# A change to a kernel

A Trainium2 kernel in raw Bass. Each change is traced through the code before it is run; then its result is given, and at the end why.

## The inputs

From the reference program:

~~~python
D_MODEL = 1024
BATCH = 1
SEQ = 256
DEPTH = 1
CHUNK = 64
EPS = 1e-6
NEG_BIG = -1e30
HG_HEADS = 8
HG_DK = 128
HG_DV = 128
HG_QK = HG_HEADS * HG_DK
HG_W = HG_HEADS * HG_DV
ML_HEADS = 4
ML_DQK = 128
ML_DV = 256
ML_CONV = 4
ML_QK = ML_HEADS * ML_DQK
ML_W = ML_HEADS * ML_DV
MB_HEADS = 16
MB_P = 64
MB_GROUPS = 4
MB_N = 128
MB_CONV = 4
MB_W = MB_HEADS * MB_P
MB_CONV_DIM = MB_W + 2 * MB_GROUPS * MB_N
D_FF = 2816
FFN_CONV = 3
N_BRANCH = 3
IN_SPLITS = (HG_QK, HG_QK, HG_W, HG_W,
             2 * ML_QK, ML_W, 2 * ML_HEADS, ML_W,
             MB_W, MB_CONV_DIM, MB_HEADS,
             N_BRANCH * D_MODEL)
N_IN = sum(IN_SPLITS)
DEPTH_2 = 2
GRID_W = 64
CTX_LEN = 256
A_WIDTH = D_MODEL // 4
A_GROUPS = 4
A_GDIM = A_WIDTH // A_GROUPS
CHUNK_2 = 128
B_HEAD_DIM = 64
B_HEADS = (D_MODEL // 2) // B_HEAD_DIM
B_KV_HEADS = B_HEADS // 4
B_WIDTH = B_HEADS * B_HEAD_DIM
WINDOW = 128
BLOCK = 128
C_V_DIM = 64
C_QK_DIM = C_V_DIM // 2
C_HEADS = (D_MODEL // 4) // C_V_DIM
def setup_inputs(seed=0):
    out = dict(first_inputs(seed))
    for name, value in second_inputs(seed + 1).items():
        if name != "x":
            out[name + "_2"] = value
    return out
def setup_inputs(seed=0):
    import zlib
    import numpy as np
    out = dict(_drawn_inputs(seed))
    spreads = {}
    factors = {'hg_norm_g': 3.815,
     'ml_conv_b': 8.0,
     'ml_norm_g': 4.073,
     'mb_conv_b': 4.33,
     'ffn_conv_b': 4.489,
     'b_ada_2': 4.096,
     'norm1_g_2': 8.0,
     'norm2_g_2': 8.0,
     'a_bs_2': 8.0,
     'b_qnorm_2': 8.0,
     'b_knorm_2': 8.0,
     'b_sink_2': 8.0,
     'c_qnorm_2': 8.0,
     'c_knorm_2': 8.0,
     'c_lam_2': 8.0,
     'c_subln_2': 64.0,
     'conv_b_2': 8.0}
    for name, (base, spread) in spreads.items():
        noise = np.random.default_rng([zlib.crc32(name.encode()), seed]).standard_normal(out[name].shape)
        drawn = base * np.exp(spread * noise) if base else spread * noise
        out[name] = jnp.asarray(drawn.astype(out[name].dtype))
    for name, factor in factors.items():
        out[name] = (out[name] * factor).astype(out[name].dtype)
    return out
~~~

## The kernel

This version passes the check below. Parts that the changes do not touch are left out, as marked.

~~~python
from contextlib import ExitStack, contextmanager
import numpy as np
import concourse.bass as bass
from concourse import mybir
F32 = mybir.dt.float32
F32R = mybir.dt.float32r
U8 = mybir.dt.uint8
ALU = mybir.AluOpType
ACT = mybir.ActivationFunctionType
AX = mybir.AxisListType
P = 128
D = 1024
DT = D // P
S = 256
# ... lines 15 to 30 left out
LAYERS = 2
# ... lines 32 to 35 left out
        self.handle, self.base, self.total = handle, 0, 0
# ... lines 37 to 42 left out
    def at(self, n):
        return self.handle, self.base + n
# ... lines 45 to 55 left out
class Core:
    def __init__(self, nc, ctx):
        self.nc, self.ctx, self.signals = nc, ctx, {}
        self.psum = ctx.enter_context(nc.psum_tensor("acc_psum", [P, 8, BANK], F32))
# ... lines 60 to 85 left out
    def wait_loaded(self, eng, c):
        eng.wait_ge(self.loaded[c % RING].handle, 16 * (c // RING + 1))
# ... lines 88 to 108 left out
    def split_low(self, eng, g, by):
# ... lines 110 to 112 left out
        for i, piece in enumerate(self.pieces(c)):
            eng.wait_ge(self.high_ready.handle, 2 * g + i + 1)
# ... lines 115 to 117 left out
    def wait_parts(self, pe, g, k, kt):
        if k in (0, (kt + 1) // 2):
            handle, before = self.low_parts(self.place(g))
            pe.wait_ge(handle, before + (1 if k == 0 else 2))
    def release(self, sp, g, side=None):
        c1 = self.place(g)
        c1 = len(self.stream) - 1 if c1 is None else c1
        for c in range(self.released, c1 + 1):
            if self.stream[c][1]:
                handle, before = self.low_parts(c)
                sp.wait_ge(handle, before + 2)
# ... lines 129 to 134 left out
        at = self.shifted(self.place(g), g, slice(0, kt * n))
# ... lines 136 to 144 left out
        mm = nc.tensor.matmul(out[c:c + 32, :], stationary[:, c:c + 32], moving, start=start, stop=stop, skip_group_check=True,
                              tile_position=(0, c))
# ... lines 147 to 159 left out
class Modulation:
# ... lines 161 to 165 left out
        self.core, self.cond, self.select, self.bias, self.result, self.sums = core, cond, select, bias, result, sums
# ... lines 167 to 169 left out
        core, slot = self.core, self.core.ring[:, c % RING, :].rearrange("p (k n) -> p k n", k=DT)
# ... lines 171 to 182 left out
    def last(self, n):
# ... lines 184 to 193 left out
        core, g = self.core, n // self.TOGETHER
# ... lines 195 to 210 left out
class RowModulation:
    def __init__(self, core, bias, result):
        self.core, self.bias, self.result = core, bias, result
        self.taken = 0
        self.multiplied, self.rows_ready, self.rows_in = (core.sig(n) for n in ("rows_multiplied", "cond_rows_ready", "cond_rows_loaded"))
    def dot(self, dve, n, c):
        core, slot = self.core, self.core.ring[:, c % RING, :].rearrange("p (j k) -> p j k", j=2)
# ... lines 218 to 220 left out
        else:
            dve.wait_ge(self.multiplied.handle, n)
# ... lines 223 to 236 left out
class TokenNorm:
    def __init__(self, core, name, X, H, streams, ident, bank, idle=None, between=(0, 0, 0)):
        self.core, self.X, self.H, self.streams, self.ident, self.bank = core, X, H, streams, ident, bank
# ... lines 240 to 242 left out
        self.squared, self.summed, self.rooted, self.turned, self.spread_out, self.folded = (core.sig(f"{name}_norm_{n}") for n in (
            "squared", "summed", "rooted", "turned", "spread", "folded"))
# ... lines 245 to 248 left out
        self.before = {id(x): x.total for x in [self.squared, self.summed, self.rooted, self.turned, self.spread_out, self.folded]
                       + self.valued + self.highed + self.lowed}
    def at(self, signal, n):
        return signal.handle, self.before[id(signal)] + n
    def square(self, act, p):
        for st in self.owners:
# ... lines 255 to 263 left out
        for st in self.owners:
# ... lines 265 to 267 left out
        core = self.core
# ... lines 269 to 281 left out
        core = self.core
        for k, st in enumerate(self.streams):
# ... lines 284 to 294 left out
        core = self.core
# ... lines 296 to 301 left out
        core, per = self.core, self.n // len(biases)
# ... lines 303 to 307 left out
    def reciprocal(self, dve):
        dve.wait_ge(*self.at(self.rooted, 1))
        self.core.nc.vector.reciprocal(self.tokens, self.tokens).then_inc(*self.turned.one())
    def spread(self, pe):
        core = self.core
        self.fill(1)
        pe.wait_ge(*self.at(self.turned, 1))
# ... lines 315 to 321 left out
    def value(self, dve, t, k=0):
        st = self.streams[k]
# ... lines 324 to 328 left out
        st = self.streams[k]
# ... lines 330 to 337 left out
        st = self.streams[k]
# ... lines 339 to 391 left out
class NormBehind(Hook):
    def __init__(self, norm, written, pairs):
        self.norm, self.written, self.pairs = norm, written, pairs
# ... lines 395 to 397 left out
    def act(self, act, n):
        if n - 1 in self.pairs:
# ... lines 400 to 402 left out
            act.wait_ge(*self.written.at(2 * p + 2))
# ... lines 404 to 407 left out
class ContextAhead(Hook):
# ... lines 409 to 415 left out
    def act(self, act, n):
        if n == 1:
            act.wait_ge(self.norm.core.sig("context_ready").handle, 16)
# ... lines 419 to 437 left out
    def __init__(self, core, i, adaM, pv, rows=None):
        self.core, self.i, self.adaM, self.pv, self.rows = core, i, adaM, pv, rows
# ... lines 440 to 447 left out
        core, nc, pv, lamc, scratch = self.core, self.core.nc, self.pv, self.core.lam, self.core.lam[:, 4:]
# ... lines 449 to 472 left out
class Store(Hook):
    def __init__(self, core, out, X, written):
        self.core, self.out, self.X, self.written, self.stored = core, out, X, written, core.sig("output_stored")
    def sp(self, sp, t):
        sp.wait_ge(*self.written.at(t + 1))
        sp.dma_start(self.out[t * P:(t + 1) * P, :], self.X[:, t, 0:S]).then_inc(*self.stored.dma())
class BranchNorm:
    def __init__(self, core, b, src, gain, gate, roots, per_root, Y):
        self.core, self.b, self.src, self.gain, self.gate, self.roots, self.per, self.Y = core, b, src, gain, gate, roots, per_root, Y
# ... lines 482 to 489 left out
        nc, psum, sq = self.core.nc, self.core.psum, self.core.norm_sq
# ... lines 491 to 505 left out
    def value(self, dve, link, p):
# ... lines 507 to 526 left out
    at, n = {}, 0
    for name, w in items:
        at[name] = (n, w)
# ... lines 530 to 541 left out
CON_AT, CON_N = pack_columns(CONS)
SMALL = [L for L in LEVELS if L <= 16]
LEV_N = (len(SMALL) + 1) * 32
def build(nc, a, out):
    with ExitStack() as ctx:
        core = Core(nc, ctx)
# ... lines 548 to 551 left out
        core.first_gain, core.first_weight = (sb(n, [P, DT])[:, :] for n in ("first_gain", "first_weight"))
        H = tuple(sb(n, [P, DT, 2 * S], F32R) for n in ("h_high", "h_low"))
        core.ones = sb("ones", [P, P])
        core.eps = sb("eps", [P, 4 + LAYERS])
        core.norm_sq = sb("norm_sq", [P, 4, 512])
        core.norm_rt = sb("norm_rt", [P, 2048])
        core.norm_tokens = sb("norm_tokens", [P, 8])
# ... lines 559 to 563 left out
        core.gate_columns = sb("gate_columns", [P, ST, 3, MB_H])
        core.lam = sb("lam", [P, 4 + 64])
# ... lines 566 to 577 left out
        ident = cn("ident")
# ... lines 579 to 611 left out
        with nc.Block() as core.block:
# ... lines 613 to 615 left out
            def _(sp):
# ... lines 617 to 619 left out
                o_, w_ = CON_AT["ident"]
                sp.dma_start(con[:, o_:o_ + w_], a["con"][:, o_:o_ + w_]).then_inc(*sig("identity_ready").dma())
# ... lines 622 to 649 left out
            written = sig("proj_bank_free")
# ... lines 651 to 656 left out
            for i in range(LAYERS):
                last = i == LAYERS - 1
# ... lines 659 to 668 left out
                with arena(f"arena_attention{i}"):
                    joined = attention_layer(core, a, i, X, H, pr, pv, cn, view, ident, small, adaM[i], xnorm,
                                             [written.at(n) for n in (-3, -2)])
                with ExitStack() as held:
# ... lines 673 to 675 left out
                    if last:
                        norm2 = TokenNorm(core, "second", X, H, streams, ident, 6, 7, (3, 3, 7))
                    else:
                        norm2 = TwoNorms(TokenNorm(core, "second", X, H, streams[:1], ident, 6),
                                         TokenNorm(core, "context", X, H, streams[1:], ident, 7), core.eps[:, 0:1])
# ... lines 681 to 683 left out
                    rest = out_projection(core, a, H, T, *joined, residual(2), norm2, core.eps[:, 0:1], side)
                    if last:
                        store = Store(core, out, X, written)
                        hooks = [[store]]
                    else:
# ... lines 689 to 697 stand in the diff
                sp.wait_ge(store.stored.handle, 16 * DT)
def hybrid_block(core, a, X, H, pr, pv, cn, con, view, ident, causal, small, mod, norm2):
    nc, sig, psum = core.nc, core.sig, core.psum
    W8 = DT * S
# ... lines 702 to 728 left out
    at = 0
# ... lines 730 to 739 left out
    done, act_read, dve_read = sig("unit_done"), sig("unit_read_by_act"), sig("unit_read_by_dve")
# ... lines 741 to 782 left out
    def hg_scores(pe, i):
        n, h4 = i // GROUPS, i % GROUPS
        L, bank = levels[n], 3 + i % 4
# ... lines 786 to 792 left out
        for e in range(2):
# ... lines 794 to 797 left out
            for t in range(2):
                for ks, qs, size in hg_squares(L):
                    o_ = (2 * e + t) * 32 if L <= 16 else (2 * e + t) * P + qs
# ... lines 801 to 804 left out
    def hg_queries(dve, n, h4):
        L = levels[n]
# ... lines 807 to 813 left out
        at, by = blocks(q, h4, half, 1), total(half, h4, 0)
# ... lines 815 to 822 left out
        at = blocks(k, h4, half, 0)
# ... lines 824 to 832 left out
        out, ps = (x.rearrange("p (n c) -> p n c", n=4) for x in (
            spare[:, h4 // 2, h4 % 2 * P:(h4 % 2 + 1) * P], psum[:, 3 + i % 4, 0:P]))
        nc.vector.copy_predicated(out, mask, ps).then_inc(*put.one())
    def hg_expand(act, h4):
        act.wait_ge(*put.at(ON_DIAGONAL - GROUPS + h4 + 1))
        for c in range(0, P, 32):
            rows = slice(c, c + 32)
            nc.scalar.activation(hg_attn(h4, rows, rows), hg_diagonals(h4)[rows], ACT.Copy).then_inc(*expanded.one())
    def hg_keep_large(act, i):
        L, h4, ps = levels[i // GROUPS], i % GROUPS, psum[:, 3 + i % 4, :]
# ... lines 843 to 893 left out
    def gate_weights_high(act):
        act.wait_ge(wg_ready.handle, 16)
        nc.scalar.activation(wgh, wg, ACT.Copy).then_inc(*wg_high.one())
# ... lines 897 to 1074 left out
        bank = 5 + j % 2
# ... lines 1076 to 1088 left out
        ins = nc.vector.scalar_tensor_tensor(ytmp, xbc[:, XS + j, :], pr("mb_d", j), psum[:, 5 + j % 2, 0:S], ALU.mult, ALU.add)
# ... lines 1090 to 1092 left out
    with core.phase() as block:
        @block.sync
        def _(sp):
# ... lines 1096 to 1101 left out
            for half in range(2):
                sp.wait_ge(x_ready[half].handle, 16)
            sp.wait_ge(par_ready.handle, 16)
            sp.wait_ge(*ml.low.at(8))
            sp.dma_start(X[:, :, S:2 * S], a["ctx"].rearrange("(k p) t -> p k t", p=P)).then_inc(*sig("context_ready").dma())
            sp.wait_ge(core.sig("constants_ready").handle, 16)
        @block.tensor
        def _(pe):
# ... lines 1110 to 1149 left out
            pe.wait_ge(identity.handle, 16)
            norm1.spread(pe)
            for n in range(UNITS):
                if n == 1:
                    pe.wait_ge(con_ready.handle, 16)
# ... lines 1155 to 1191 left out
        def _(act):
# ... lines 1193 to 1196 left out
            def evict(n):
# ... lines 1198 to 1229 left out
                ins.then_inc(*act_read.one())
# ... lines 1231 to 1244 left out
            for p in range(DT // 2):
                if p % 2 == 0:
                    act.wait_ge(x_ready[p // 2].handle, 16)
# ... lines 1248 to 1251 left out
            for n in range(UNITS + 1):
                if n < UNITS:
                    high(n + 1)
                if n == 0:
                    act.wait_ge(par_ready.handle, 16)
# ... lines 1257 to 1326 left out
        def _(dve):
# ... lines 1328 to 1380 left out
            dve.wait_ge(par_ready.handle, 16)
            norm1.parts(dve)
            for n in range(UNITS + 1):
                if n == 1:
                    dve.wait_ge(con_ready.handle, 16)
                    nc.vector.tensor_reduce(mod.select, cn("ident").rearrange("p (g s) -> p s g", g=4)[:, 0:mod.ROWS, :], AX.X, ALU.add)
# ... lines 1387 to 1453 left out
    core.taken = UNITS
def out_projection(core, a, H, T, operand, order, banks, first_use, residual, norm, eps, side):
    nc, units = core.nc, 4
    acc, free = core.sig("proj_acc_ready"), core.sig("proj_bank_free")
    g0 = core.taken
    core.taken += units
# ... lines 1460 to 1464 left out
    norms = (norm.first, norm.later) if split else (norm,)
    whole = units - 1 if split else units
    bank = lambda i: core.psum[:, banks[i % len(banks)], :]
    with core.phase() as block:
        @block.sync
        def _(sp):
            if side:
                for handle, value in first_use[0]:
                    sp.wait_ge(handle, value)
                sp.dma_start(side.rows[:, :, :].rearrange("p a b -> p (a b)"), a["cond_rows"]).then_inc(*side.rows_in.dma())
            core.release(sp, g0 + units, side)
        @block.tensor
        def _(pe):
            for n in range(whole):
                w = core.parts(g0 + n, DT, UNIT)
                for j in range(2):
                    i = 2 * n + j
                    if i >= len(banks):
                        pe.wait_ge(*free.at(i - len(banks) + 1))
                    else:
                        for handle, value in first_use.get(banks[i], ()):
                            pe.wait_ge(handle, value)
                    for at, k in enumerate(order if i == 0 else range(DT)):
# ... lines 1488 to 1491 left out
                        mm = product(nc, core.psum[:, banks[i % len(banks)], 0:T], [p[:, k, j * P:(j + 1) * P] for p in w],
# ... lines 1493 to 1499 left out
            else:
                n, w = whole, core.parts(g0 + whole, DT, UNIT)
                for s_ in range(2):
                    for j in range(2):
                        i = 2 * n + 2 * s_ + j
                        pe.wait_ge(*free.at(i - len(banks) + 1))
# ... lines 1506 to 1516 left out
        def _(act):
            for n in range(units):
# ... lines 1519 to 1521 left out
                if side and n == 0:
                    act.wait_ge(side.rows_in.handle, 16)
# ... lines 1524 to 1529 left out
            act.wait_ge(*free.at(2 * units))
# ... lines 1531 to 1537 left out
        def _(dve):
# ... lines 1539 to 1547 left out
            if split:
                dve.wait_ge(*acc.at(2 * units + 1))
                residual(2 * units - 2, bank(2 * units), (1,)).then_inc(*free.one())
            norms[0].reciprocal(dve)
    def last_residual(dve):
        dve.wait_ge(*acc.at(0))
        residual(2 * units - 1, bank(2 * units + 1), (1,)).then_inc(*free.one())
    return last_residual, free
def feed_forward(core, tag, X, H, T, norm, cw, cb, lead, residual, up_banks, first_use, done_before, down_banks, hooks, side=None, rest=None):
# ... lines 1557 to 1559 left out
    with (nc.sbuf_tensor(f"u_high{tag}", [P, n, T], F32R) as uh, nc.sbuf_tensor(f"u_low{tag}", [P, n, T], F32R) as ul,
# ... lines 1561 to 1568 left out
        for p, first in enumerate(range(0, FFT, n)):
# ... lines 1570 to 1573 left out
            last = {b: max(i for i in range(tiles) if up_banks[i % len(up_banks)] == b) for b in up_banks}
            first_use = {b: [free.at(last[b] + 1 - tiles)] for b in up_banks}
            down(core, (uh, ul), T, seg == 1, down_banks, first_use, residual, hooks[p], side,
                 ROW_RIDES[f"down{p}"] if side else ())
            written = core.sig("proj_bank_free")
            lastd = {b: max(i for i in range(DT) if down_banks[i % len(down_banks)] == b) for b in down_banks}
            first_use = {b: [written.at(lastd[b] + 1 - DT)] for b in down_banks}
            done_before = core.sig("proj_acc_ready")
def up(core, H, T, first, n_units, lead_tap, conv3, tmp, uh, ul, norm, banks, first_use, done_before, side=None, rides=(), rest=None):
    nc, psum = core.nc, core.psum
# ... lines 1584 to 1594 left out
    with core.phase() as block:
# ... lines 1596 to 1599 left out
        def _(pe):
            for n in range(n_units):
                w = core.parts(g0 + n, DT, UNIT)
                together = norm is not None and n == 0
                if together and split:
                    for j in range(2):
                        for handle, value in first_use.get(banks[j], ()):
                            pe.wait_ge(handle, value)
# ... lines 1608 to 1623 left out
                for a_ in range(2 * DT):
                    k, j = (a_ // 2, a_ % 2) if together else (a_ % DT, a_ // DT)
                    i = 2 * n + j
                    if k == 0 and i >= len(banks):
                        pe.wait_ge(*free.at(i - len(banks) + 1))
                    elif k == 0:
                        for handle, value in first_use.get(banks[i], ()):
                            pe.wait_ge(handle, value)
# ... lines 1632 to 1670 left out
        def _(act):
# ... lines 1672 to 1690 left out
            for n in range(n_units + 1):
# ... lines 1692 to 1701 left out
                if n:
                    act.wait_ge(*prod.at(n))
                    nc.scalar.activation(uh[:, n - 1, :], tmp[:, 2 * ((n - 1) % 2), :], ACT.Copy).then_inc(*hi.one())
# ... lines 1705 to 1710 left out
def down(core, u, T, both, banks, first_use, residual, hooks, side, rides):
    nc, psum = core.nc, core.psum
    acc, free, past, lo = (core.sig(n) for n in ("proj_acc_ready", "proj_bank_free", "proj_first_half_done", "up_low_ready"))
    per = 2 if both else 1
    units = per * DT
# ... lines 1716 to 1724 left out
    with core.phase() as block:
# ... lines 1726 to 1732 left out
        def _(pe):
            for n in range(units):
                t, h = n // per, n % per
                w = core.parts(g0 + n, FFH, P)
                if h == 0 and t >= len(banks):
                    pe.wait_ge(*free.at(t - len(banks) + 1))
                elif h == 0:
                    for handle, value in first_use.get(banks[t], ()):
                        pe.wait_ge(handle, value)
# ... lines 1742 to 1785 left out
def attention_layer(core, a, i, X, H, pr, pv, cn, view, ident, small, adaM, norm, banks_read):
    nc, sig, psum = core.nc, core.sig, core.psum
    last = i == LAYERS - 1
    lam_init = 0.8 - 0.6 * float(np.exp(-0.3 * i))
    NT, NQ = 4, 2 if last else 4
    T = NQ * P
    ORDER = (6, 5, 7, 4, 2, 3, 1, 0)
    if last:
        HU = [(6, 1), (6, 0), (5, 0), (7, 1), (7, 0), (4, 1), (4, 0), (2, 0), (3, 0), (1, 0), (0, 0)]
    else:
        HU = [(6, 1), (5, 1), (6, 0), (5, 0)] + [(u, half) for u in (7, 4, 2, 3, 1, 0) for half in (1, 0)]
    NS = len(HU)
# ... lines 1798 to 1804 left out
    GAP = 3 if last else 2
    B0 = NC + GAP
    units = [("C", t, h) for t in range(NQ) for h in range(4)] + [None] * GAP + [("B", t, h) for t in range(NQ) for h in range(4)]
    U = len(units)
    TURNED = (4, 0, 1, 2, 3)
    def real(u):
        return 0 <= u < U and units[u] is not None
    def rank(u):
        return sum(1 for x in units[:u] if x)
# ... lines 1814 to 1816 left out
    at = 0
    def take(a_, b_):
        nonlocal at
        v_ = view(at, a_, b_)
# ... lines 1821 to 1824 left out
    bv1 = take(NT, 2 * 65).rearrange("p t (h c) -> p t h c", h=2)
    cv = take(NT, 4 * 64)
    ws_t = take(1, 512)[:, 0]
    OB, OC = take(8, 65), take(4, 64)
    ETx = take(4, 512)
    ET = ETx.rearrange("p (u g) k -> p u g k", u=2)
    cols = take(1, 512)[:, 0]
    used = 0
    def columns_of(*shape):
        nonlocal used
        n = int(np.prod(shape))
        v_ = cols[:, used:used + n]
# ... lines 1837 to 1842 left out
    csum, crec, cmix = columns_of(NT, 8), columns_of(NT, 8), columns_of(NT, 4)
    nsink = columns_of(8)
    E = core.norm_rt[:, :].rearrange("p (u g k) -> p u g k", u=2, g=2)
# ... lines 1846 to 1849 left out
    done, act_read, reduced = sig("half_unit_done"), sig("half_unit_read"), sig("squares_reduced")
# ... lines 1851 to 1853 left out
    tu, tu_act, tu_dve = sig("turned"), sig("turned_read_by_act"), sig("turned_read_by_dve")
    scr, mxr, exr, tb, tbc, ov, ovr = (sig(n) for n in (
        "at_scores_ready", "at_max_ready", "at_exp_ready", "at_turned", "at_turned_read", "at_out_ready", "at_out_read"))
    snk, snk_exp = sig("sinks_added"), sig("sinks_exp")
    su, su_read = sig("side_written"), sig("side_read")
# ... lines 1859 to 1863 left out
    def long(u):
        return units[u][1] < 2
    def two_turns(u):
        return units[u][0] == "B" and long(u)
    def turns_before(u):
# ... lines 1869 to 1879 stand in the diff
        sinv = cn("sin_" + kind, t * w, w).rearrange("p (x e f) -> p x e f", x=2, e=2)
        m1 = m[:, 0:n * w].rearrange("p (n w) -> p n w", n=n)
        m2 = m[:, n * w:2 * n * w].rearrange("p (n w) -> p n w", n=n)
        z5, m5 = (v_.rearrange("p n (x e f) -> p n x e f", x=2, e=2) for v_ in (zz, m2))
        nc.vector.tensor_tensor(m1, zz, cosv, ALU.mult)
# ... lines 1885 to 1891 left out
    with core.phase() as block:
# ... lines 1893 to 1899 left out
        def _(pe):
            def scores(u):
                kind, t, h = units[u]
                k0, nk = keys(u)
                bank = 2 + 2 * (u % 2)
                if u >= 2:
                    pe.wait_ge(*exr.at(rank(u - 1)))
# ... lines 1907 to 1914 left out
                for m in range(2):
# ... lines 1916 to 1919 left out
                    mm = nc.tensor.matmul(psum[:, bank + m, 0:nk], TT[r:r + n, jq, t * P:(t + 1) * P],
                                          TT[r:r + n, jk, k0:k0 + nk], start=True, stop=True, tile_position=(r, 0))
                mm.then_inc(*scr.one())
            def turn(u, second):
                kind, t, h = units[u]
# ... lines 1925 to 1968 stand in the diff
                pe.wait_ge(*prep_c.at(1))
                if not last:
                    pe.wait_ge(*final_done.at(1))
                for j in range(4):
                    src = (zcq if j < 2 else zck)[:, :, j % 2 * P:(j % 2 + 1) * P]
                    for t in range(NQ if j < 2 else NT):
                        mm = nc.tensor.transpose(psum[:, 2 + j, t * P:(t + 1) * P], src[:, t, :], ident)
                    mm.then_inc(*tu.one())
            def turn_b(part):
                if part == 0:
                    pe.wait_ge(*prep_b.at(1))
                    pe.wait_ge(*exr.at(NC))
                else:
                    pe.wait_ge(*tbc.at(NC))
                for n in range(4) if part == 0 else (4,):
                    j = TURNED[n]
                    src = (lambda t: zq[:, t, j * P:(j + 1) * P]) if j < 4 else (lambda t: zk[:, t, :])
                    for t in range(NQ if j < 4 else NT):
                        mm = nc.tensor.transpose(psum[:, 2 + n, t * P:(t + 1) * P], src(t), ident)
                    mm.then_inc(*tu.one())
            def side_use(n, tokens):
# ... lines 1990 to 1999 stand in the diff
                    if j == 0:
                        pe.wait_ge(*prep_a.at(1))
                        pe.wait_ge(*ws_in.at(16))
                    for e in range(2):
                        g = 2 * j + e
                        out = psum[:, bank, e * NQ * 64:(e + 1) * NQ * 64].rearrange("p (t c) -> p t c", t=NQ)
                        mm = nc.tensor.matmul(out, wsT[:, g, :], zav[:, 0:NQ, g * 64:(g + 1) * 64], start=True, stop=True,
                                              skip_group_check=True)
                else:
# ... lines 2009 to 2014 left out
                    for t in tokens:
                        mm = nc.tensor.transpose(psum[:, bank, t * P:(t + 1) * P], src[:, t, c:c + P], ident)
# ... lines 2017 to 2034 left out
            for s in range(NS):
# ... lines 2036 to 2038 left out
                if s >= 2:
                    pe.wait_ge(*act_read.at(s - 1))
# ... lines 2041 to 2045 left out
                for a_ in range(2 * DT):
# ... lines 2047 to 2050 left out
                    if e == 0 and x_first:
                        pe.wait_ge(*norm.at(norm.lowed[1 if last else 0], k + 1))
# ... lines 2053 to 2069 left out
        def _(act):
            link = linker(act, sig("act_chain"))
            def evict(s):
# ... lines 2073 to 2098 left out
                ins.then_inc(*act_read.one())
# ... lines 2100 to 2103 left out
            def turned_b(part):
                for n in part:
                    n_ = (NT if n == 0 else NQ) * P
                    act.wait_ge(*tu.at(4 + n + 1))
                    nc.scalar.activation(TT[:, TURNED[n], 0:n_], psum[:, 2 + n, 0:n_], ACT.Copy).then_inc(*tu_act.one())
            def exps(u):
                kind, t, h = units[u]
                nk = keys(u)[1]
                act.wait_ge(*mxr.at(rank(u + 1)))
                if u >= 2:
                    act.wait_ge(*tb.at(turns_before(u - 1)))
                for m in range(2):
                    c = 4 * m + h if kind == "B" else 2 * h + m
                    scale = (ssq if kind == "B" else sscq)[:, t, c:c + 1]
                    ins = nc.scalar.activation(E[:, u % 2, m, 0:nk], psum[:, 2 + 2 * (u % 2) + m, 0:nk], ACT.Exp,
                                               bias=nb[:, 2 * u + m:2 * u + m + 1], scale=scale,
                                               **({} if kind == "B" else {"accum_out": csum[:, t, c:c + 1]}))
                ins.then_inc(*exr.one())
            def copy(u, second):
                nk = keys(u)[1]
                if second and not two_turns(u):
                    return
# ... lines 2126 to 2137 stand in the diff
                    copy(st - 2, 0)
                if real(st - 1):
                    exps(st - 1)
                if real(st - 2):
                    copy(st - 2, 1)
                for t in range(NQ):
# ... lines 2144 to 2146 left out
            def side_read(n):
                what, j = SIDE[n]
                if what == "cat":
                    act.wait_ge(*su.at(n + 1))
                    nc.scalar.activation(H[0][:, j, 0:T], psum[:, side_bank(n), 0:T], ACT.Copy).then_inc(*cat_high.one())
            cat_high = sig("cat_high")
            if last:
# ... lines 2154 to 2163 left out
            for s in range(NS + 1):
                if s >= 1:
                    evict(s - 1)
                if s == slot_c + 3:
                    for j in (0, 2):
                        n_ = (NQ if j < 2 else NT) * P
                        act.wait_ge(*tu.at(j + 1))
                        nc.scalar.activation(TT[:, 5 + j, 0:n_], psum[:, 2 + j, 0:n_], ACT.Copy).then_inc(*tu_act.one())
# ... lines 2172 to 2191 left out
            for st in TAIL:
                step(st)
                if st == TAIL[2]:
# ... lines 2195 to 2197 left out
                    act.wait_ge(*c_done.at(NQ))
# ... lines 2199 to 2203 left out
        def _(dve):
# ... lines 2205 to 2212 left out
            def prepare(s):
# ... lines 2214 to 2218 left out
                dve.wait_ge(*act_read.at(s + 1))
# ... lines 2220 to 2270 left out
            def maxima(u):
                kind, t, h = units[u]
                nk, bank = keys(u)[1], 2 + 2 * (u % 2)
                dve.wait_ge(*scr.at(rank(u + 1)))
# ... lines 2275 to 2287 left out
            def mix(u):
                kind, t, h = units[u]
                nk = keys(u)[1]
                dve.wait_ge(*exr.at(rank(u + 1)))
                r_ = crec[:, t, 2 * h:2 * h + 2]
                link(nc.vector.reciprocal(r_, csum[:, t, 2 * h:2 * h + 2]))
                link(nc.vector.scalar_tensor_tensor(cmix[:, t, h:h + 1], csum[:, t, 2 * h:2 * h + 1], lamc[:, 2:3], r_[:, 1:2],
                                                    ALU.mult, ALU.mult))
                a_ = E[:, u % 2, 0, 0:nk]
                nc.vector.scalar_tensor_tensor(a_, E[:, u % 2, 1, 0:nk], cmix[:, t, h:h + 1], a_, ALU.mult, ALU.add).then_inc(*mixed.one())
            def out(u):
# ... lines 2299 to 2308 stand in the diff
                    (finish_b if kind == "B" else finish_c)(t)
            def add_sinks(t):
                view_ = nb[:, 2 * B0 + 8 * t:2 * B0 + 8 * t + 8].rearrange("p (j g) -> p g j", g=2)
                dve.wait_ge(*mxr.at(NC + 4 * t + 4))
                nc.vector.tensor_tensor(tot[:, t, :].rearrange("p (g j) -> p g j", g=2), view_,
                                        nsink.rearrange("p (g j) -> p g j", g=2), ALU.subtract).then_inc(*snk.one())
            def finish_b(t):
# ... lines 2316 to 2318 left out
                o_ = zq[:, t, :].rearrange("p (h c) -> p h c", h=8)
                link(nc.vector.tensor_tensor(o_, OB[:, :, 0:64], tot[:, t, :].unsqueeze(2).broadcast_to([P, 8, 64]), ALU.mult))
                dve.sem_inc(*b_done.one())
            def finish_c(t):
                d_ = zcq[:, t, :].rearrange("p (h c) -> p h c", h=4)
                sq_ = tmp[:, 0:256].rearrange("p (h c) -> p h c", h=4)
                nc.vector.tensor_tensor(d_, OC, pr(f"subln{i}", 0, 64).unsqueeze(1).broadcast_to([P, 4, 64]), ALU.mult)
                link(nc.vector.tensor_tensor(sq_, OC, OC, ALU.mult))
                link(nc.vector.tensor_reduce(subs[:, t, :], sq_, AX.X, ALU.add))
                dve.sem_inc(*c_done.one())
            def step(st):
                if real(st - 4):
                    out(st - 4)
                if real(st):
# ... lines 2333 to 2335 left out
                for t in range(NQ):
                    if st == B0 + 4 * t + 4:
                        add_sinks(t)
            def side_read(n):
                what, j = SIDE[n]
                if what == "mix":
# ... lines 2342 to 2348 stand in the diff
                if what == "cat":
                    dve.wait_ge(*cat_high.at(n - 1))
                    nc.vector.tensor_tensor(H[1][:, j, 0:T], psum[:, side_bank(n), 0:T], H[0][:, j, 0:T].bitcast(F32), ALU.subtract)\
                        .then_inc(*su_read.one())
            norm.reciprocal(dve)
            nc.vector.memset(bv1[:, :, :, 64:65], 1.0).then_inc(*ones_r.one())
            nc.vector.tensor_scalar(nsink, pr(f"sink{i}", 0, 8), -1.0, None, ALU.mult)
            def parts(k):
                for t in range(DT + 1):
                    if t < DT:
                        norm.value(dve, t, k)
                    if t >= 1:
                        norm.low(dve, t - 1, k)
            if last:
# ... lines 2363 to 2371 left out
            for s in range(NS + 1):
# ... lines 2373 to 2393 left out
                if s == slot_b + (1 if last else 2):
# ... lines 2395 to 2397 left out
            for st in TAIL:
# ... lines 2399 to 2401 left out
                if st == TAIL[4]:
                    dve.wait_ge(*sub_s.at(1))
                    link(nc.vector.reciprocal(subs[:, 0:NQ, :], subs[:, 0:NQ, :]))
                    for j in range(2):
                        cc = zcq[:, 0:NQ, j * P:(j + 1) * P].rearrange("p t (h c) -> p t h c", h=2)
                        nc.vector.tensor_tensor(cc, cc, subs[:, 0:NQ, 2 * j:2 * j + 2].unsqueeze(3).broadcast_to([P, NQ, 2, 64]),
# ... lines 2408 to 2415 stand in the diff
    return joined, order, banks, reads
def constants():
    con = {}
    con["ident"] = np.eye(P, dtype=np.float32)
    s, t = np.meshgrid(np.arange(P), np.arange(P), indexing="ij")
# ... lines 2421 to 2445 left out
def units_of(w, cols=UNIT):
    w = np.asarray(w)
    w = w.reshape(-1, w.shape[-2], w.shape[-1])
    L, K, N = w.shape
# ... lines 2450 to 2515 left out
~~~

## The check

Each version is built for the chip and then run in the instruction-level simulator with its race detector on. The run must end, and the outputs must be finite and agree with the reference within bounds. A version can fail by a data race, a semaphore race, a deadlock, NaN or inf, wrong values, a read of memory that it has not written, or a refusal by the build. The simulator fills memory that was never written with NaN and refuses most reads of bytes that still belong to an earlier tile.

## Change 1, to the kernel above

~~~diff
--- before.py
+++ after.py
@@ -689,9 +689,9 @@
                         xnorm, _ = norms_of(i + 1)
                         hooks = [[], [NormBehind(xnorm, written, {2 * p + 1: p for p in range(4)}), AttentionAhead(core, i + 1, adaM[i + 1], pv, rows)]]
                     feed_forward(core, f"2_{i}", X, H, T, norm2, lambda k, t: pr(f"cw{i}", k * 44 + t), lambda t: pr(f"cb{i}", t), 1, residual(5),
-                                 (2, 3, 4, 5, 0, 1, 7, 6) if last else (0, 1, 2, 3, 4, 5, 7, 6),
-                                 {b: [written.at(n)] for b, n in (((2, -1), (3, 0), (4, -5), (5, -4), (0, -3), (1, -2)) if last else
-                                                                  ((0, -4), (1, -3), (2, -2), (3, -1), (4, 0), (5, 1)))},
+                                 (2, 3, 4, 5, 0, 1, 7, 6) if last else (4, 5, 0, 1, 2, 3, 7, 6),
+                                 {b: [written.at(n)] for b, n in (((2, -5), (3, -4), (4, -3), (5, -2), (0, -1), (1, 0)) if last else
+                                                                  ((4, -4), (5, -3), (0, -2), (1, -1), (2, 0), (3, 1)))},
                                  sig("proj_acc_ready"), (2, 3, 4, 5, 0, 1), hooks, side, rest)
             @core.block.sync
             def _(sp):
@@ -1869,11 +1869,20 @@
         return sum(2 if two_turns(x) else 1 for x in range(u) if units[x])
     def keys(u):
         return (0, 512) if long(u) else (S, S)
+    TURNS = [(u, second) for u in range(U) if units[u] for second in range(2 if two_turns(u) else 1)]
+    def turn_bank(u, second):
+        return 6 if units[u][0] == "C" else (6, 1)[second if two_turns(u) else u % 2]
+    def copies_before(u, second):
+        n = TURNS.index((u, second))
+        same = [m for m in range(n) if turn_bank(*TURNS[m]) == turn_bank(u, second)]
+        return same[-1] + 1 if same else 0
+    def values_at(u):
+        return u % 2 * S
     SIDE = [("mix", 0), ("mix", 1)] + [("cat", j) for j in (0, 1, 6, 7, 2, 3, 4, 5)]
     def side_at(st):
         return range(6, len(SIDE)) if st == TAIL[-1] else [st - TAIL[0] - 3] if 3 <= st - TAIL[0] < 9 else []
     def side_bank(n):
-        return n % 2 if n < 8 else n - 4
+        return 0 if n < 6 else n - 4
     def rope(dve, link, zz, n, w, t, kind, m):
         f = w // 4
         cosv = cn("cos_" + kind, t * w, w).unsqueeze(1).broadcast_to([P, n, w])
@@ -1925,44 +1934,44 @@
                 nk = keys(u)[1]
                 if second and not two_turns(u):
                     return
-                use = turns_before(u) + second
                 if kind == "C":
                     pe.wait_ge(*mixed.at(rank(u + 1)))
                 elif not second:
                     pe.wait_ge(*exr.at(rank(u + 1)))
-                if use:
-                    pe.wait_ge(*tbc.at(use))
+                if copies_before(u, second):
+                    pe.wait_ge(*tbc.at(copies_before(u, second)))
+                elif turn_bank(u, second) == 1:
+                    pe.wait_ge(*act_read.at(NS))
                 if u == B0:
                     pe.wait_ge(*tu_act.at(5))
                 for m in (0,) if kind == "C" else (second,) if long(u) else (0, 1):
                     for kt in range(nk // P):
                         c = kt * P if long(u) else m * S + kt * P
-                        mm = nc.tensor.transpose(psum[:, 6, c:c + P], E[:, u % 2, m, kt * P:(kt + 1) * P], ident)
+                        mm = nc.tensor.transpose(psum[:, turn_bank(u, second), c:c + P], E[:, u % 2, m, kt * P:(kt + 1) * P], ident)
                 mm.then_inc(*tb.one())
             def values(u):
                 kind, t, h = units[u]
                 k0, nk = keys(u)
                 pe.wait_ge(*tbc.at(turns_before(u + 1)))
-                if rank(u):
-                    pe.wait_ge(*ovr.at(rank(u)))
+                if rank(u) > 1:
+                    pe.wait_ge(*ovr.at(rank(u) - 1))
                 if u == B0:
                     pe.wait_ge(*ones_r.at(1))
                 for m in range(2 if kind == "B" else 1):
                     for kt in range(nk // P):
                         if kind == "B":
-                            o_, v_ = psum[:, 7, 65 * m:65 * m + 65], bv1[:, k0 // P + kt, m, :]
+                            o_, v_ = psum[:, 7, values_at(u) + 65 * m:values_at(u) + 65 * m + 65], bv1[:, k0 // P + kt, m, :]
                         else:
-                            o_, v_ = psum[:, 7, 0:64], cv[:, k0 // P + kt, 64 * h:64 * h + 64]
+                            o_, v_ = psum[:, 7, values_at(u):values_at(u) + 64], cv[:, k0 // P + kt, 64 * h:64 * h + 64]
                         mm = column_groups(nc, o_, ET[:, u % 2, m, kt * P:(kt + 1) * P], v_, kt == 0, kt == nk // P - 1)
                 mm.then_inc(*ov.one())
             def first_part(st):
                 if real(st - 2):
                     turn(st - 2, 0)
+                    turn(st - 2, 1)
                 if real(st):
                     scores(st)
             def second_part(st):
-                if real(st - 2):
-                    turn(st - 2, 1)
                 if real(st - 3):
                     values(st - 3)
             def turn_c():
@@ -1990,10 +1999,10 @@
                 what, j = SIDE[n]
                 bank = side_bank(n)
                 if tokens.start == 0:
-                    if n < 2:
+                    if n == 0:
                         pe.wait_ge(*act_read.at(NS))
-                    elif n < 8:
-                        pe.wait_ge(*su_read.at(n - 1))
+                    elif n < 6:
+                        pe.wait_ge(*su_read.at(n))
                     else:
                         pe.wait_ge(*exr.at(rank(U)))
                 if what == "mix":
@@ -2126,12 +2135,13 @@
                 act.wait_ge(*tb.at(turns_before(u) + second + 1))
                 if not second and u >= 2:
                     act.wait_ge(*ov.at(rank(u - 1)))
+                turned = psum[:, turn_bank(u, second), :]
                 if units[u][0] == "C":
-                    ins = nc.scalar.activation(ET[:, u % 2, 0, 0:nk], psum[:, 6, 0:nk], ACT.Copy)
+                    ins = nc.scalar.activation(ET[:, u % 2, 0, 0:nk], turned[:, 0:nk], ACT.Copy)
                 elif long(u):
-                    ins = nc.scalar.activation(ET[:, u % 2, second, :], psum[:, 6, :], ACT.Copy)
+                    ins = nc.scalar.activation(ET[:, u % 2, second, :], turned, ACT.Copy)
                 else:
-                    ins = nc.scalar.activation(ET[:, u % 2, :, 0:nk], psum[:, 6, :].rearrange("p (m k) -> p m k", m=2), ACT.Copy)
+                    ins = nc.scalar.activation(ET[:, u % 2, :, 0:nk], turned.rearrange("p (m k) -> p m k", m=2), ACT.Copy)
                 ins.then_inc(*tbc.one())
             def step(st):
                 if real(st - 2):
@@ -2299,10 +2309,10 @@
                 kind, t, h = units[u]
                 dve.wait_ge(*ov.at(rank(u + 1)))
                 if kind == "B":
-                    ps = psum[:, 7, 0:130].rearrange("p (m c) -> p m c", m=2)
+                    ps = psum[:, 7, values_at(u):values_at(u) + 130].rearrange("p (m c) -> p m c", m=2)
                     nc.vector.tensor_copy(OB[:, h:8:4, :], ps).then_inc(*ovr.one())
                 else:
-                    nc.vector.tensor_scalar(OC[:, h, :], psum[:, 7, 0:64], crec[:, t, 2 * h:2 * h + 1], None, ALU.mult)\
+                    nc.vector.tensor_scalar(OC[:, h, :], psum[:, 7, values_at(u):values_at(u) + 64], crec[:, t, 2 * h:2 * h + 1], None, ALU.mult)\
                         .then_inc(*ovr.one())
                 if h == 3:
                     dve.wait_ge(*ovr.at(rank(u + 1)))
@@ -2342,7 +2352,7 @@
                     dve.wait_ge(*su.at(n + 1))
                     for e in range(2):
                         g = 2 * j + e
-                        ps = psum[:, n % 2, e * NQ * 64:(e + 1) * NQ * 64].rearrange("p (t c) -> p t c", t=NQ)
+                        ps = psum[:, side_bank(n), e * NQ * 64:(e + 1) * NQ * 64].rearrange("p (t c) -> p t c", t=NQ)
                         u_ = zau[:, 0:NQ, g * 64:(g + 1) * 64]
                         ins = nc.vector.scalar_tensor_tensor(u_, ps, pr(f"a_bs{i}", g), u_, ALU.add, ALU.mult)
                     ins.then_inc(*su_read.one())
@@ -2408,8 +2418,8 @@
                                                 ALU.mult).then_inc(*sub_s.one())
                 for n in side_at(st):
                     side_read(n)
-    banks = (2, 3, 4, 5, 0, 1)
-    reads = {b: [exr.at(0)] for b in (2, 3)} | {b: [su_read.at(0)] for b in (4, 5, 0, 1)}
+    banks = (0, 1, 2, 3, 4, 5)
+    reads = {0: [su_read.at(6 - len(SIDE))], 1: [tbc.at(0)]} | {side_bank(n): [su_read.at(n + 1 - len(SIDE))] for n in range(6, len(SIDE))}
     order = [j for what, j in SIDE if what == "cat"]
     def joined(pe, k):
         pe.wait_ge(*su_read.at(order.index(k) + 1 - len(order)))
~~~

### Trace

1. The hunks, in order.
- Feed-forward call: `up_banks` and the `written` offsets for banks 0 to 5, both layers.
- Helpers: `TURNS`, `turn_bank` (banks 6 and 1), `copies_before` on `tbc`, `values_at` (column 0 or 256), `side_bank` (bank 0, then 2 to 5).
- PE: `turn` waits per bank; `values` waits `ovr` one lower and writes half of bank 7; `turn(u,1)` moves ahead of `scores`.
- `side_use`: waits on `act_read` and `su_read`.
- ACT `copy`: reads `turn_bank`.
- DVE `out`: reads `values_at`. DVE `mix` side read: reads `side_bank(n)`.
- Tail: `banks` and `reads` for `out_projection`.

2. Feed-forward offsets, last layer. `out_projection` has units = 4, so i = 0..7 over banks (0,1,2,3,4,5). The last users are bank 2 at i=2, 3 at 3, 4 at 4, 5 at 5, 0 at 6 and 1 at 7. Releases are i+1 of 8, giving -5, -4, -3, -2, -1, 0. The diff has exactly these.
In the split layer, i = 0..5 and then `2 * n + 2 * s_ + j` = 6..9, landing on banks 0, 1, 2, 3. Ten releases exist, but the tenth is `last_residual`, returned and issued later through `rest`, so the total at the call is 9. Bank 4: 5-9 = -4; bank 5: -3; bank 0: -2; bank 1: -1; bank 2: 0; bank 3: +1. The diff agrees, and bank 3 stands sixth in `up_banks`, away from the first two products. This closes. The down banks, and with them `written.at(-3), written.at(-2)` for the next attention layer, are unchanged.

3. Turn banks. C units use 6; a long B unit uses 6 then 1; a short one uses 6 or 1 by parity. `TURNS` lists uses in PE issue order, because `turn(u,0)` and `turn(u,1)` are now adjacent. ACT runs `copy(st - 2, 0)`, `exps(st - 1)`, `copy(st - 2, 1)`, so `tbc` increments come in the same order. The second turn of B0 is the first use of bank 1, so `copies_before` returns 0 and it waits `act_read.at(NS)`. The next unit's second turn is TURNS index NC+3; the earlier one is NC+1, so it waits `tbc` NC+2, the copy that read bank 1. For a short unit the same rule finds the latest copy of its own bank. This closes.

4. Could the moved `turn(u,1)` deadlock? At PE step st it needs `exr` of st-2, issued by ACT in step st-1, and the preceding unit's bank 1 copy, also from step st-1. Neither needs `scores(st)`. The wait on `act_read.at(NS)` needs the last half unit to precede step B0+2 in PE order; the placement of steps within the `NS` loop is left out. The ACT wait `c_done.at(NQ)` just after step TAIL[2], and the DVE finish of the last C unit at step NC+3, fit a TAIL that starts near there, but do not prove it. No failure is shown.

5. E and ET reuse. `exps(u)` waits `tb.at(turns_before(u - 1))`, covering both turns of u-2. `copy(u,0)` waits `ov.at(rank(u - 1))`, so ET of u-2 has been consumed. Both hold with the second turn earlier.

6. Side banks. n = 0..5 share bank 0; use n waits `su_read.at(n)`, which counts all earlier reads. The DVE `su_read` for a cat follows `cat_high`, so ACT has read too. n = 6..9 use banks 2..5 after `exr.at(rank(U))`; DVE maxima on them precede exps by `mxr`. The mix read now uses `side_bank(n)` = 0, matching its writer. Closed.

7. Projection reads. With ten side uses, bank 0 waits total-4, which is 6, or use n=5. Bank 1 waits the full `tbc`. Banks 2..5 wait counts 7..10. All name the last reader.

8. Bank 7 bytes. Columns reach 256+130 = 386 of 512, which fits. Does the lowered count protect the same half? Within a kind, unit u waits `ovr.at(rank(u) - 1)`, covering u-2. Across the gap in the last layer, NC = 8, GAP = 3 and B0 = 11, odd like unit 7, while the wait is 7: units 0..6 only. Is half 1 then overwritten before `out(7)`? Unit 7 has h=3, so DVE waits `ovr.at(rank(u + 1))` at its step 11 before `maxima(11)` in that or a later step. `maxima(11)` leads by `mxr` to `exps(11)`, the turn, `tbc` and `values(11)`. Ordered. In the other layer B0 = 18 is even and unit 16 is absent; unit 14 is covered by count 15.
Accumulation: `start` clears bits over the whole bank and quadrant, but all groups are issued in order by PE and each ends before the next opens, and finished data stays. Closed on values.

9. Is the other half safe while PE writes? Take C units, u = 5. `values(4)` runs at PE step 7 and increments `ov` to 5. DVE `out(4)`, at its step 8, waits `ov` 5 and reads `psum[:, 7, values_at(u):values_at(u) + 64]`, columns 0..63 of bank 7. PE step 8 runs `turn(6)`, `scores(8)`, then `values(5)`, which writes columns 256..319 of bank 7 after `ovr.at(4)`. Count 4 is `out(0)` to `out(3)`; `out(4)` gives 5. The old line waited `ovr.at(5)`.

10. Does another wait order `out(4)` before `values(5)`? `tbc` for unit 5 comes from ACT step 7, whose waits are `tb` and `ov.at(rank(u - 1))` = 4: PE events. `scores(8)` waits `exr.at(rank(7))` = 7, that is `exps(6)`, which needs `mxr` of unit 6, from DVE's earlier step 6. `turn(6)` needs `mixed` 7; the place of `mix` within the DVE step is left out, but it needs only `exr` 7, so it belongs naturally to DVE step 7, ahead of `out(4)` in step 8. No printed edge runs from `out(4)` to `values(5)`.
For B units mid-run there is no `mixed` wait at all: `turn(u+1)` needs `exr`, `scores(u+3)` needs `exr` of u+2, and those reach DVE no further than the maxima of units up to u+1. `out(u-1)` sits in DVE step u+3. The last B unit is the same, without the turn and the scores between. Only after an h=3 unit could DVE's own wait matter, and PE does not see it in that same step.

11. Is that sharing harmful when the columns differ? The Trainium skill's PSUM page says a TensorE write and a VectorE read on one bank and quadrant at once collide even at disjoint columns, with wrong data read. `values` writes all four 32-partition groups through `column_groups`, and `out` reads all 128 partitions. Thus bank 7 is accessed by PE and DVE in the same quadrants without order. The check counts a PSUM bank conflict as a data race if its detector works by bank; a detector that works by bytes would see only disjoint columns.

12. Weighing. Bank bookkeeping for 0 to 6, side reads and offsets closes. A remaining fault is in `if rank(u) > 1`: `ovr.at(rank(u) - 1)` frees half a bank while DVE may still read the other half. It exists from the second unit on in either layer, before any output, and a bank-aware detector meets it first. The unseen step placement is a minor deadlock risk. The forecast is a PSUM bank conflict on bank 7, with real doubt over whether the detector looks at banks or at bytes.

Verdict before the run: it fails with a data race (chance of passing: 42 in 100).

### Result

The version failed with a data race.

~~~text
PsumBankConflict: PSUM bank conflict (core 0): PE WRITE(acc_psum) and the earlier DVE READ(acc_psum) both use PSUM bank 7, partitions 0-31, and nothing orders them: the earlier instruction is DVE instruction #868 and engine PE is only synchronized with DVE instructions through #865.
Prior Instruction I-12110 : DVE TensorScalarPtr wait:S[at_out_ready]>=1 out=[dt.float32@arena_attention0_set+13840:[[17280, 128], [1, 64]]] in=[dt.float32@acc_psum_set+3584:[[4096, 128], [1, 64]], dt.float32@arena_attention0_set+16544:[[17280, 128], [1, 1]]] op0=AluOpType.mult reverse0=False op1=AluOpType.bypass reverse1=False apply_transpose=False is_tensor_scalar_addr=False is_scalar_tensor_tensor=False is_tensor_tensor_scan=False negate_second_output=False  update:S[at_out_read]++1
Current Instruction I-10219 :  PE Matmult wait:S[at_turned_read]>=2 out=[dt.float32@acc_psum_set+3840:[[4096, 32], [1, 64]]] in=[dt.float32@arena_attention0_set+11848:[[17280, 128], [1, 64]], dt.float32@arena_attention0_set+15120:[[17280, 128], [1, 32]]] start_tensor_calc=True stop_tensor_calc=False tile_size=(128, 32) tile_position=(0, 0) 
~~~

## Trying a fix

Step 9 found it: DVE #868 is `out(0)` (offset 3584, bank 7), PE I-10219 is `values(1)` (3840, column 256). One bank needs the full `ovr` count. Also, `first_use[0]`, now count 6 of ten, gates `side.rows`, which likely reuses attention memory; bank 5 restores ten.

~~~diff
--- before.py
+++ after.py
@@ -1470,5 +1470,5 @@
         def _(sp):
             if side:
-                for handle, value in first_use[0]:
+                for handle, value in first_use[banks[-1]]:
                     sp.wait_ge(handle, value)
                 sp.dma_start(side.rows[:, :, :].rearrange("p a b -> p (a b)"), a["cond_rows"]).then_inc(*side.rows_in.dma())
@@ -1954,6 +1954,6 @@
                 k0, nk = keys(u)
                 pe.wait_ge(*tbc.at(turns_before(u + 1)))
-                if rank(u) > 1:
-                    pe.wait_ge(*ovr.at(rank(u) - 1))
+                if rank(u):
+                    pe.wait_ge(*ovr.at(rank(u)))
                 if u == B0:
                     pe.wait_ge(*ones_r.at(1))
~~~

Each `values(u)` now waits for every earlier `out`, so PE and DVE never meet in bank 7. The wait points one DVE step back, to an `out` issued before `maxima` of that step, so no cycle arises. The rows DMA waits for the tenth side read, as before the change. What remains is a fault hidden behind the first: the wait of bank 1 on `act_read.at(NS)`, or left-out side steps now sharing bank 0. That risk is modest. Chance of passing: 80 in 100.

The patched version passed the check.

The run confirms the `ovr` edit, not on a chip: it orders each `out` before the next `values`, a cure that gives up their overlap, so `values_at` no longer buys any. The `first_use` edit, a guess about left-out memory, is not proven. "never meet in bank 7" holds for `values` and `out`; `TokenNorm` is given bank 7 too. "one DVE step back" is false: `values(st - 3)` awaits `out(st - 4)` of the same-numbered step. That `maxima` follows `out` in that step rests on left-out lines; the run's end shows that no cycle arose.

## Why change 1 failed

The deciding rule, in the message and in the Trainium skill's PSUM page, is that ordering goes by bank and quadrant, not by address; the page measures colliding reads returning wrong data. On a chip the collision needs the write and the read to overlap in time; the failing version was not run on one. Before the change `if rank(u):` with `ovr.at(rank(u))` made each PE write follow the preceding DVE read.

The trace in hindsight. Steps 9 to 11 decided it: the lowered `ovr` wait, then the bank rule. The worked pair was unit 5 against `out(4)`; the first reported is unit 1 against `out(0)`, where no `ovr` wait exists at all, as step 12's "from the second unit on" allows.

Step 10 is false in "`scores(u+3)` needs `exr` of u+2": the wait is `exr.at(rank(u + 2))`, units through u+1. Its conclusion stands. It also rested on the unseen place of `mix`; the reported pair confirms the missing edge.

The byte-or-bank doubt is settled: between two engines in PSUM, the detector works by bank and quadrant. Step 4's deadlock doubt rested on left-out placement; the patched version keeps that turn order and ran to its end. Step 7 did not follow `first_use[0]` to the SP load it also gates. Two details are wrong without bearing on the verdict: step 1 lists `up_banks` for both layers, but the last layer's tuple is the same before and after; in step 6 the wait `su_read.at(n)` starts at n = 1, and use 0 waits `act_read.at(NS)`.

To carry over. When a change splits one PSUM bank between two units and relaxes a wait, check whether the accesses of any two engines to the same quadrants of that bank are still ordered, reads against reads included: accesses to disjoint columns in one bank and quadrant still collide if they overlap in time.
